# A change to a kernel

A Trainium2 kernel in raw Bass. Each change is traced through the code before it is run; then its result is given, and at the end why.

## The inputs

From the reference program:

~~~python
D_MODEL = 1024
BATCH = 1
SEQ = 256
DEPTH = 2
PLE_DIM = 256
SC_WIDTH = 512
SC_CONV = 3
GLA_HEADS = 4
GLA_DK = 64
GLA_DV = 128
GLA_GATE_RANK = 16
GLA_TAU = 16.0
GLA_CHUNK = 64
MLA_HEADS = 4
MLA_NOPE = 128
MLA_ROPE = 64
MLA_V = 128
MLA_Q_RANK = 256
MLA_KV_RANK = 128
ROPE_THETA = 10000.0
Q_BLOCK = 128
N_GROUPS = 8
EXPERTS_PER_GROUP = 8
N_EXPERTS = N_GROUPS * EXPERTS_PER_GROUP
TOP_K = 2
EXPERT_HIDDEN = 256
MOE_BLOCK = 128
DN_ALPHA = (2 * DEPTH) ** 0.25
DN_BETA = (8 * DEPTH) ** -0.25
LN_EPS = 1e-5
RMS_EPS = 1e-6
GLA_QK = GLA_HEADS * GLA_DK
GLA_VW = GLA_HEADS * GLA_DV
MLA_QK = MLA_NOPE + MLA_ROPE
MLA_VW = MLA_HEADS * MLA_V
IN_SPLIT_SIZES = (SC_WIDTH, SC_WIDTH, SC_WIDTH,
                  GLA_QK, GLA_QK, GLA_VW, GLA_GATE_RANK, GLA_VW,
                  MLA_Q_RANK, MLA_KV_RANK, MLA_ROPE,
                  D_MODEL, D_MODEL, D_MODEL)
BR_WIDTH = SC_WIDTH + GLA_VW + MLA_VW
kernel_name = "hybrid_conv_gla_mla_hmoe_deepnorm"
~~~

The reference program's inputs, by name, type and shape:

~~~text
x: float32 [1, 256, 1024]
p: float32 [2, 1, 256, 256]
positions: int32 [1, 256]
ln0_g: float32 [1024]
ln0_b: float32 [1024]
w_in: float32 [2, 1024, 6608]
w_conv: float32 [2, 3, 512]
w_gla_gate: float32 [2, 16, 256]
b_gla_gate: float32 [2, 256]
gla_norm_g: float32 [2, 128]
mla_q_norm_g: float32 [2, 256]
mla_kv_norm_g: float32 [2, 128]
w_uq: float32 [2, 256, 768]
w_ukv: float32 [2, 128, 1024]
w_br: float32 [2, 1536, 1024]
w_o: float32 [2, 1024, 1024]
ln1_g: float32 [2, 1024]
ln1_b: float32 [2, 1024]
w_grp: float32 [2, 1024, 8]
b_grp: float32 [2, 8]
w_exp: float32 [2, 1024, 8, 8]
b_exp: float32 [2, 8, 8]
w_gate: float32 [2, 64, 1024, 256]
w_up: float32 [2, 64, 1024, 256]
w_down: float32 [2, 64, 256, 1024]
ln2_g: float32 [2, 1024]
ln2_b: float32 [2, 1024]
w_ple_gate: float32 [2, 1024, 1024]
b_ple_gate: float32 [2, 1024]
w_ple_up: float32 [2, 256, 1024]
ln3_g: float32 [2, 1024]
ln3_b: float32 [2, 1024]
~~~

## The kernel

This version passes the check below. Parts that the changes do not touch are left out, as marked.

~~~python
from contextlib import ExitStack
import numpy as np
import concourse.bass as bass
from concourse import mybir
F32 = mybir.dt.float32
I32 = mybir.dt.int32
U32 = mybir.dt.uint32
ALU = mybir.AluOpType
ACT = mybir.ActivationFunctionType
AX = mybir.AxisListType
D, SEQ, DEPTH, PLE = 1024, 256, 2, 256
T, K = SEQ // 128, D // 128
SC, GH, DK, DV, LR, CH = 512, 4, 64, 128, 16, 64
TAU = 16.0
MH, NOPE, ROPE, MV, QR, KVR = 4, 128, 64, 128, 256, 128
NG, EPG, NE, HID = 8, 8, 64, 256
# ... lines 17 to 19 left out
NLG = NG + NE
# ... lines 21 to 27 left out
C_GATE = C_LAT + LAT
RING = 12
SLOT = 2048
GROUPS = NE // 4
OVER = 16
ALLG = GROUPS + OVER // 4
ROUND = 2
# ... lines 35 to 38 left out
BROW = {"a": 0, "b": 1, "c": 2}
# ... lines 40 to 48 left out
assert len(JOBS) % 4 == 0
JOBS_OF = [len([j for j in JOBS[p::4] if j != "none"]) for p in range(4)]
UNITS = ["lat0", "lat1", "gr0", "gr1", "gqk0", "gqk1", "gv0", "gv1", "uq", "ukv", "ab0", "ab1", "ac0", "ac1",
# ... lines 52 to 54 left out
        UNITS += [f"gate_{_b}{_h}0", f"gate_{_b}{_h}1", f"wbr_{_b}{_h}"]
UNITS += ["wo_0", "wo_1", "wo_2", "wo_3", "ln1"]
MOE0 = len(UNITS)
MOE_UNITS = ALLG * 12
TAIL = ["p", "pup", "pgw0", "pgw1", "pgw2", "pgw3", "bple", "ln2", "ln3"]
# ... lines 60 to 66 stand in the diff
    order, last, landings, over_landings, layers = list(range(RING)), {}, {}, {}, []
    last[order[-1]], landings[order[-1]] = 0, 1
    for L in range(DEPTH):
        r = [order[(MOE0 + i) % RING] for i in range(RING)]
        gate = [[EARLY + j for j in range(4)], [r[6], LATE, r[7], r[8]]]
        up = [[EARLY + 4, EARLY + 5, r[0], r[1]], [r[9], r[10], SIG, MERGED]]
        down = [r[2:6], [r[11], XSLOT, r[4], r[5]]]
        slots = [order[q % RING] for q in range(MOE0)]
        for s in range(ALLG):
            slots += gate[s % 2] + up[s % 2] + down[s % 2]
        slots += [r[0], r[1], r[2], r[3], r[6], r[7], r[8], r[9], r[10]]
        prev, land, over = [], [], []
        for i in range(RING, SLOTS):
            last[i] = None
        for q, slot in enumerate(slots):
            prev.append(last.get(slot))
            last[slot] = 1 + L * PER_LAYER + q
            table = over_landings if MOE0 + 12 * MID <= q < MOE0 + 12 * (MID + OVERG) else landings
            table[slot] = table.get(slot, 0) + 1
            land.append(landings.get(slot, 0))
            over.append(over_landings.get(slot, 0))
        carried = order[-1]
        order = [r[4], r[5], r[11], r[0], r[1], r[2], r[3], r[6], r[7], r[8], r[9], r[10]]
        layers.append(dict(slots=slots, prev=prev, land=land, over=over, carried=carried))
# ... lines 91 to 98 stand in the diff
        def sb(name, shape, dt=F32):
            return ctx.enter_context(nc.sbuf_tensor(name, shape, dt))
        def sem(name):
            return ctx.enter_context(nc.semaphore(name))
        ring = sb("ring", [128, RING, SLOT])
        x = sb("x", [128, T, D])
        xT = sb("xT", [128, K, SEQ])
        ident = sb("ident", [128, 128])
        gmask = sb("gmask", [128, 128], I32)
        smask = sb("smask", [128, 128])
        tri = sb("tri", [128, 128])
        ones = sb("ones", [128, 128])
        iota = sb("iota", [128, NE])
        iota32m = sb("iota32m", [128, 7])
        cos = sb("cos", [128, T, ROPE // 2])
        sin = sb("sin", [128, T, ROPE // 2])
        pads = sb("pads", [128, 2560])
# ... lines 116 to 129 stand in the diff
        mv = sb("mv", [128, T, 2])
        rstd = sb("rstd", [128, T])
        NS = 19592
        S = sb("scratch", [128, NS])
        used = [0]
        def area(n):
            o = used[0]
            used[0] += n
            assert used[0] <= NS, used[0]
# ... lines 139 to 149 left out
        merged = v2(oM, K, SEQ)
# ... lines 151 to 183 left out
        assert used[0] == slot0 + 8 * SLOT
# ... lines 185 to 189 left out
        ybT = v2(oK, GH, SEQ)
# ... lines 191 to 196 left out
        glrT = za[0:LR, 0, :]
        gmask_f = qk[:, 0, 0:128]
        used[0] = 0
        Pw = [v2(area(256), T, 128) for _ in range(2)]
        NR = 4 * (ALLG + 1)
        rankx = v2(area(T * NR), T, NR)
        wx = v2(area(T * NR), T, NR)
        nov = v2(area(NE), NE)
        cum = v2(area(NE), NE)
        ov = v2(area(4 * OVER), 4, OVER)
# ... lines 207 to 213 stand in the diff
        PwT = pads[:, 1792:2048]
        Psel = [pads[:, 2048 + 256 * i:2304 + 256 * i].rearrange("p (t n) -> p t n", t=T) for i in range(2)]
        lg = pads[:, 1024:1168].rearrange("p (t n) -> p t n", t=T)
        rt = pads[:, 1168:1296].rearrange("p (t n) -> p t n", t=T)
        asg = pads[:, 1296:1424].rearrange("p (t n) -> p t n", t=T)
        alpha_ident = pads[:, 1424:1552]
        big = [pads[:, 1024 * i:1024 * i + 1024].rearrange("p (a b) -> p a b", a=OVER) for i in range(2)]
        oe = sb("oe", [128, OVER + 1], I32)
        idx = sb("idx", [128, 4, 8], U32)
# ... lines 223 to 226 left out
        ps = ctx.enter_context(nc.psum_tensor("ps", [128, 8, 512], F32))
        full = [sem(f"job_full{p}") for p in range(4)]
        free = [sem(f"job_free{p}") for p in range(4)]
        landed = [sem(f"landed{i}") for i in range(SLOTS)]
        over_landed = [sem(f"over_landed{i}") for i in range(SLOTS)]
        ring_free = sem("ring_free")
# ... lines 233 to 249 left out
        P_ready, gathered, xg_a, xg_d = sem("P_ready"), sem("gathered"), sem("xg_by_act"), sem("xg_by_dve")
        pwt_full, pwt_ready = sem("pwt_full"), sem("pwt_ready")
        h_full, silu_ready, h_ready = sem("h_full"), sem("silu_ready"), sem("h_ready")
        ht_full, ht_ready = sem("ht_full"), sem("ht_ready")
        y_full, y_ready = sem("y_full"), sem("y_ready")
        combined = sem("combined")
# ... lines 256 to 259 left out
        def bank(p, i=0):
# ... lines 261 to 280 left out
        def slot_ap(i):
            if i < RING:
                return ring[:, i, :]
            if i == XSLOT:
                return x.rearrange("p t d -> p (t d)")
            o = slot0 + SLOT * (i - RING)
            return S[:, o:o + SLOT]
        def unit(name, L):
            return slot_ap(PLAN[L]["slots"][unit_pos(name)])
        def wait_unit(eng, name, L):
            q = unit_pos(name)
            eng.wait_ge(landed[PLAN[L]["slots"][q]], 16 * PLAN[L]["land"][q])
        def wait_ln3(eng, L):
            if L:
                wait_unit(eng, "ln3", L - 1)
            else:
                eng.wait_ge(landed[PLAN[0]["carried"]], 16)
        def once(eng, name, L):
            eng.wait_ge(ev[name], L + 1)
        def alone(eng):
            eng.sem_inc(passed, 1)
        class Chain:
            def __init__(self, eng, s):
                self.eng, self.s, self.base, self.c = eng, s, 0, 0
            def link(self, ins):
                self.c += 1
                ins.then_inc(self.s, 1)
                self.eng.wait_ge(self.s, self.base + self.c)
        def xT_turn(L, rnd, t):
            return 6 * L + 2 * rnd + t + 1
        def power(L, what, t=0):
# ... lines 312 to 315 left out
        def _(sp):
            def issue(q, L, src, dst):
                wait_slot(q, L)
                sp.dma_start(dst, src).then_inc(landed[PLAN[L]["slots"][q]], 16)
            def wait_slot(q, L):
                slot, prev = PLAN[L]["slots"][q], PLAN[L]["prev"][q]
                if prev is not None:
                    sp.wait_ge(ring_free, prev + 1)
# ... lines 324 to 326 left out
                elif slot == SIG:
                    sp.wait_ge(sig_used, 4 * L + 4)
                elif slot == MERGED:
                    sp.wait_ge(ring_free, 1 + L * PER_LAYER + unit_pos("wo_3") + 1)
                elif slot >= RING:
                    reader = unit_pos("wbr_b1" if slot == LATE else "gate_c11")
                    sp.wait_ge(ring_free, 1 + L * PER_LAYER + reader + 1)
# ... lines 334 to 338 left out
            def small_loads(L):
                sp.wait_ge(x_ready, 6 * L + 1)
                sp.dma_start(wlr[:, :, :], a["w_in"][L:L + 1, :, C_LR:C_LR + LR]
                               .rearrange("l (k p) n -> p (l k) n", p=128)).then_inc(small, 16)
                sp.dma_start(wgg[:, :], a["w_gla_gate"][L:L + 1, :, :].rearrange("l r n -> (l r) n")).then_inc(small, 16)
                sp.dma_start(gnorm[:, :], a["gla_norm_g"][L:L + 1, :].to_broadcast([128, DV])).then_inc(small, 16)
                sp.dma_start(vec[0:12, :], a["w_conv"][L:L + 1, :, :].rearrange("l k (t p) -> (l k t) p", p=128)).then_inc(small, 16)
                sp.dma_start(vec[12:14, :], a["b_gla_gate"][L:L + 1, :].rearrange("l (t p) -> (l t) p", p=128)).then_inc(small, 16)
                sp.dma_start(vec[14:16, :], a["mla_q_norm_g"][L:L + 1, :].rearrange("l (t p) -> (l t) p", p=128)).then_inc(small, 16)
                sp.dma_start(vec[16:17, :], a["mla_kv_norm_g"][L:L + 1, :]).then_inc(small, 16)
                sp.dma_start(wr[:, :, 0:NG], a["w_grp"][L:L + 1, :, :].rearrange("l (k p) n -> p (l k) n", p=128)).then_inc(small, 16)
                sp.dma_start(wr[:, :, NG:NLG], a["w_exp"][L:L + 1, :, :].rearrange("l (k p) n -> p (l k) n", p=128)).then_inc(small, 16)
                sp.dma_start(br[:, 0:NG], a["b_grp"][L:L + 1, :].to_broadcast([128, NG])).then_inc(small, 16)
                sp.dma_start(br[:, NG:NLG], a["b_exp"][L:L + 1, :].to_broadcast([128, NE])).then_inc(small, 16)
# ... lines 353 to 356 left out
            sp.wait_ge(pre[0], 16)
            for L in range(DEPTH):
                for q, name in enumerate(UNITS):
# ... lines 360 to 369 left out
                    elif name.startswith("gate_"):
                        c0 = C_GATE + D * BROW[name[5]] + 512 * int(name[6])
                        rows_unit(q, L, a["w_in"], 512 * int(name[7]), 4, c0, 512)
# ... lines 373 to 376 left out
                    elif name == "ln1":
                        issue(q, L, a["ln1"][L:L + 1, :, :].rearrange("l g d -> l (g d)")
                              .to_broadcast([128, 2 * D]), slot_ap(PLAN[L]["slots"][q]))
                def load(q, n, experts, arrived, step=None):
                    slot, w = PLAN[L]["slots"][q + n], (a["w_gate"], a["w_up"], a["w_down"])[n // 4]
                    if step is None:
                        wait_slot(q + n, L)
                    else:
                        sp.wait_ge(ring_free, step + (PLAN[L]["prev"][q + n] + 1))
                    alone(sp)
                    src = w[bass.ds(experts[n % 4], 1), :, :]
                    src = src.rearrange("e (p k) n -> p (e k n)", k=K) if n < 8 else \
                        src.rearrange("e (p c) n -> p (e c n)", c=2)
                    sp.dma_start(slot_ap(slot), src).then_inc(arrived[slot], 16)
                def load_group(q, experts, arrived, step=None, part=range(12)):
                    for n in part:
                        load(q, n, experts, arrived, step)
                def experts_of(s, g=None):
                    if g is None:
# ... lines 396 to 411 stand in the diff
                with sp.If(n_over > 0):
                    once(sp, "table_ready", L)
                    alone(sp)
                    with sp.Fori(0, OVERG // 2) as g:
                        for uu in range(2):
                            es = [sp.value_load(oe[0:1, bass.ds(g * 8 + (4 * uu + j), 1)], min_val=0, max_val=NE - 1)
                                  for j in range(4)]
                            load_group(MOE0 + 12 * (MID + uu), [e + L * NE for e in es], over_landed, g * 24)
                with sp.Else():
# ... lines 421 to 428 stand in the diff
                        issue(q, L, a[name][L:L + 1, :, :].rearrange("l g d -> l (g d)")
                              .to_broadcast([128, 2 * D]), slot_ap(PLAN[L]["slots"][q]))
                    elif name == "p":
                        rows_unit(q, L, a["p"], 0, T, 0, PLE)
# ... lines 433 to 436 left out
                    elif name == "bple":
                        issue(q, L, a["b_ple_gate"][L:L + 1, :].to_broadcast([128, D]),
                              slot_ap(PLAN[L]["slots"][q])[:, 0:D])
            for t in range(T):
                sp.wait_ge(xfinal, xT_turn(DEPTH, 0, t))
                sp.dma_start(a["out"][0, 128 * t:128 * t + 128, :], x[:, t, :]).then_inc(out_done, 16)
            sp.wait_ge(out_done, 16 * T)
        @block.gpsimd
        def _(pool):
            for sm in (*free, x_ready):
                pool.sem_inc(sm, 1)
# ... lines 448 to 453 left out
            pool.memset(ident[:, :], 0.0).then_inc(pool_chain, 1)
            pool.wait_ge(pool_chain, 1)
            pool.affine_select(out=ident[:, :], in_=ident[:, :], compare_op=ALU.not_equal, fill=1.0, base=0,
# ... lines 457 to 477 left out
            def rsqrt(out, ms, eps, n):
                pool.tensor_scalar(out, ms, eps, None, ALU.add).then_inc(eps_added, 1)
                pool.wait_ge(eps_added, n)
                pool.tensor_tensor(out, out, minus_half[:, 0:out.shape[1]], ALU.pow).then_inc(power_out, 1)
# ... lines 482 to 486 left out
            for L in range(DEPTH):
# ... lines 488 to 491 left out
                for i in range(3):
                    for t in range(T):
                        rsqrt_of_norm(L, f"ln{i + 1}", t, 6 * L + 2 * i + t + 3)
                    if i == 1 and L + 1 < DEPTH:
                        for t in range(T):
                            wait_full(pool, f"acc{t}", L)
                        pool.memset(pads[:, :], 0.0).then_inc(pads_zero, 1)
        @block.tensor
        def _(pe):
            mm = pe.matmul
# ... lines 502 to 505 left out
            def fm(name, units, L, nk=K, rhs=None, m_of=None):
# ... lines 507 to 512 left out
                for m in range(4):
                    for k in range(nk):
                        ins = mm(out[:, m * SEQ:m * SEQ + SEQ], w[k // per][:, k % per, m * 128:m * 128 + 128],
# ... lines 516 to 520 left out
            def tm_tile(name, units, L, ncols, t):
# ... lines 522 to 526 left out
                for k in range(K):
                    ins = mm(half(name, t)[:, 0:ncols], xT[:, k, 128 * t:128 * t + 128], w[k // 4][:, k % 4, :],
                             start=(k == 0), stop=(k == K - 1))
# ... lines 530 to 538 left out
            def pe_release(n):
                pending[0] += n
            def flush(ins):
                if pending[0]:
                    ins.then_inc(ring_free, pending[0])
# ... lines 544 to 550 stand in the diff
                    start_job(name, L)
                    if n == 0:
                        pe.wait_ge(x_ready, xT_turn(L, rnd, t) + 1)
                    for kk in range(4):
                        k = 4 * n + kk
                        ins = pe.transpose(half(name, 0)[:, kk * 128:kk * 128 + 128],
                                           x[:, t, k * 128:k * 128 + 128], ident[:, :])
# ... lines 558 to 563 left out
            def tm_quarter(name, unit_names, lhsT, L, t, n, between=None):
                start_job(name, L)
                for k in range(K):
# ... lines 567 to 569 left out
                    ins = mm(half(name, 0), lhsT[:, k, 128 * t:128 * t + 128], w[:, k % 2, n * 512:n * 512 + 512],
                             start=(k == 0), stop=(k == K - 1))
                    if k == 0:
                        flush(ins)
                    if between is not None and k == K // 2 - 1:
# ... lines 575 to 578 left out
            pe.transpose(ps[:, 6, 0:16], ln0rows, ident[0:16, 0:16]).then_inc(ln0_full, 1)
            keep_clock(half("xT0_lo", 0).rearrange("p (a n) -> p a n", a=4), IDLE["first LayerNorm"])
            transposes_of_x("xT", 0, 0, 0)
            for L in range(DEPTH):
# ... lines 583 to 628 left out
                first = True
                for h in range(MH):
                    for k in range(2):
                        ins = mm(pair("qn")[:, h * SEQ:h * SEQ + SEQ], wuq[:, k, h, 0:NOPE], cqT[:, k, :],
                                 start=(k == 0), stop=(k == 1))
                        if first:
                            flush(ins)
                            first = False
# ... lines 637 to 798 left out
                def begin_acc(t):
                    start_job(f"acc{t}", L)
                    pe.wait_ge(xfinal, xT_turn(L, 1, t))
                    for n in range(2):
                        ins = mm(half(f"acc{t}", n), alpha_ident, x[:, t, 512 * n:512 * n + 512],
# ... lines 804 to 807 left out
                once(pe, "alpha_ready", L)
# ... lines 809 to 811 left out
                keep_clock(ps[:, 7, :].rearrange("p (a n) -> p a n", a=4), IDLE["second tile"])
# ... lines 813 to 815 left out
                keep_clock(half("rank", 1).rearrange("p (a n) -> p a n", a=4), IDLE["router"])
                once(pe, "asg_ready", L)
                r = half("rank", 0)
                pe_release(1)
                flush(mm(r[:, 0:NE], tri[:, :], asg[:, 0, :], start=True, stop=True))
                mm(r[:, NE:2 * NE], tri[:, :], asg[:, 1, :], start=True, stop=False)
                mm(r[:, NE:2 * NE], ones[:, :], asg[:, 0, :], start=False, stop=True)
                mm(r[:, 2 * NE:3 * NE], ones[:, :], asg[:, 0, :], start=True, stop=False)
                ins = mm(r[:, 2 * NE:3 * NE], ones[:, :], asg[:, 1, :], start=False, stop=True)
                end_job("rank", ins)
                wait_read(pe, "logit1", L)
# ... lines 827 to 888 stand in the diff
                    if ends:
# ... lines 890 to 911 stand in the diff
                    pin = unit("p", L)[:, 0:T * PLE].rearrange("p (t n) -> p t n", t=T)
                    for i in range(2):
                        for t in range(T):
# ... lines 915 to 925 stand in the diff
                    w = unit("pup", L).rearrange("p (k n) -> p k n", k=2)
                    for k in range(2):
                        ins = mm(half(f"pu{n}", t), pT[:, k, 128 * t:128 * t + 128],
                                 w[:, k, n * 512:n * 512 + 512], start=(k == 0), stop=(k == 1))
                    if t == T - 1:
# ... lines 931 to 951 left out
        def _(act):
            ch = Chain(act, act_chain)
            link = ch.link
            def done(name, ins):
# ... lines 956 to 964 left out
            act.dma_start(slot_ap(PLAN[0]["carried"]), a["ln0"].rearrange("g d -> (g d)").unsqueeze(0).to_broadcast([128, 2 * D])
                          ).then_inc(landed[PLAN[0]["carried"]], 16)
# ... lines 967 to 979 left out
            for L in range(DEPTH):
# ... lines 981 to 1032 left out
                for t in range(T):
                    for h in range(GH):
                        i = 40 + 4 * t + h
                        ins = act.activation(junk[:, 4 * t + h, :], half("glao", t)[:, h * 128:h * 128 + 128], ACT.Square,
                                             scale=DV ** -0.5, accum_out=st[:, i:i + 1])
# ... lines 1038 to 1040 left out
                once(act, "ya_ready", L)
                for b in BRANCHES:
                    for h in range(2):
# ... lines 1044 to 1049 left out
                        done(name, act.activation(sig[n % 2].rearrange("p a n -> p (a n)"), pair(name), ACT.Sigmoid))
# ... lines 1051 to 1053 left out
                act.mul(alpha_ident, ident[:, :], ALPHA).then_inc(ev["alpha_ready"], 1)
                xT_low("x1T", L, 0, vecT[:, 17:33])
                def permuted(t):
                    wait_full(act, f"logit{t}", L)
                    act.wait_ge(xfinal, xT_turn(L, 1, t))
                    return act.copy(xT[:, :, 128 * t:128 * t + 128], x[:, t, :].rearrange("p (q k) -> p k q", k=K))
                xT_low("x1T", L, 1, vecT[:, 17:33])
                permuted(0)
                permuted(1).then_inc(ev["xp_ready"], 1)
                once(act, "gmax_ready", L)
                for t in range(T):
                    ins = act.activation(rt[:, t, 40:48], lg[:, t, 0:NG], ACT.Exp, bias=rt[:, t, 16:17],
                                         accum_out=rt[:, t, 17:18])
# ... lines 1067 to 1095 stand in the diff
                copy_out("pu1", L, pus[:, 1, :, :].rearrange("p t n -> p (t n)"), pair("pu1"))
                xT_low("x2T", L, 1, vecT[:, 33:49])
                for t in range(T):
                    for n in range(2):
                        if (t, n) == (1, 1) and L + 1 < DEPTH:
# ... lines 1101 to 1104 left out
        def _(dve):
            ch = Chain(dve, dve_chain)
            link = ch.link
            def done(name, ins):
# ... lines 1109 to 1145 left out
            dve.tensor_copy(lnT[:, :], ps[:, 6, 0:16]).then_inc(lnT_ready, 1)
# ... lines 1147 to 1168 left out
            for L in range(DEPTH):
# ... lines 1170 to 1218 left out
                last = bcum.rearrange("p i (c n) -> p i c n", c=4)[:, :, :, 63]
# ... lines 1220 to 1410 left out
                for t in range(T):
                    dve.tensor_scalar(wx[:, t, 0:NE], iota[:, :], rt[:, t, 25:26], rt[:, t, 23:24], ALU.is_equal, ALU.mult)
# ... lines 1413 to 1415 left out
                link(dve.tensor_tensor(wx[:, :, 0:NE], wx[:, :, 0:NE], big[0][:, 0:2, :], ALU.add))
                wait_full(dve, "rank", L)
                rk = half("rank", 0)
                dve.scalar_tensor_tensor(rankx[:, :, 0:NE], rk[:, 0:2 * NE].rearrange("p (t e) -> p t e", t=2), 1.0,
                                         asg, ALU.add, ALU.mult)
                ins = dve.tensor_copy(cnt, rk[:, 2 * NE:3 * NE])
                done("rank", ins)
                wait_read(dve, "rank", L)
                dve.memset(rankx[:, :, NE + OVER:NR], -1.0)
                dve.memset(wx[:, :, NE + OVER:NR], 0.0)
                link(dve.tensor_scalar(rankx[:, :, 0:NE], rankx[:, :, 0:NE], 1.0, None, ALU.subtract))
                def build_P(col, pb):
                    iota_b = iota[:, 0:32].unsqueeze(1).to_broadcast([128, 4, 32])
                    for t in range(T):
                        o = Psel[pb][:, t, :].rearrange("p (j r) -> p j r", j=4)
                        ins = dve.tensor_tensor(o, rankx[:, t, col].unsqueeze(2).to_broadcast([128, 4, 32]), iota_b,
                                                ALU.is_equal)
                    link(ins)
                    for t in range(T):
                        ins = dve.tensor_tensor(Pw[pb][:, t, :].rearrange("p (j r) -> p j r", j=4),
                                                Psel[pb][:, t, :].rearrange("p (j r) -> p j r", j=4),
# ... lines 1437 to 1442 stand in the diff
                link(dve.tensor_reduce(cum[:, 0:1], nov, AX.X, ALU.add))
                signal("over_ready", dve.tensor_copy(oe[:, OVER:OVER + 1], cum[:, 0:1]))
                def table():
                    i16 = iota[:, 0:OVER].unsqueeze(2).to_broadcast([128, OVER, NE])
                    def over_e(ap):
                        return ap.unsqueeze(1).to_broadcast([128, OVER, NE])
                    link(dve.tensor_tensor_scan(cum, ones[:, 0:NE], nov, 0.0, ALU.mult, ALU.add))
# ... lines 1450 to 1453 left out
                    link(dve.tensor_tensor(ov[:, 2, :], iota[:, 0:OVER], ov[:, 1, :], ALU.subtract))
                    link(dve.tensor_scalar(ov[:, 2, :], ov[:, 2, :], 1.0, 32.0, ALU.add, ALU.mult))
                    signal("table_ready", dve.tensor_scalar(oe[:, 0:OVER], ov[:, 0, :], float(NE - 1), None, ALU.min))
                    link(dve.tensor_tensor(big[0], over_e(iota[:, :]),
                                           ov[:, 0, :].unsqueeze(2).to_broadcast([128, OVER, NE]), ALU.is_equal))
                    for t in range(T):
                        link(dve.tensor_tensor(big[1], big[0], over_e(rankx[:, t, 0:NE]), ALU.mult))
                        link(dve.tensor_reduce(rankx[:, t, NE:NE + OVER], big[1], AX.X, ALU.add))
                        dve.tensor_tensor(rankx[:, t, NE:NE + OVER], rankx[:, t, NE:NE + OVER], ov[:, 2, :],
# ... lines 1463 to 1486 stand in the diff
                    dve.wait_ge(combined, L * (ALLG - 1) + MID)
                    table()
                    alone(dve)
# ... lines 1490 to 1497 stand in the diff
                    for sm, n in ((P_ready, 1), (xg_d, 1), (pwt_ready, 1), (h_ready, 1), (dve_chain, OVER_LINKS)):
                        dve.sem_inc(sm, n * OVERG)
# ... lines 1500 to 1508 stand in the diff
                        link(dve.bn_stats(st6[:, t, h, :], half(f"acc{t}", h)))
                    moments(t)
                for t in range(T):
                    dve.wait_ge(power_out, power(L, "ln2", t))
# ... lines 1513 to 1516 left out
                    dve.sem_inc(free[job(f"acc{t}")[0]], 1)
# ... lines 1518 to 1524 left out
                def ple(t, n):
                    o, name = slice(512 * n, 512 * n + 512), f"pg{t}{n}"
                    wait_full(dve, name, L)
                    done(name, dve.tensor_tensor(pgs[:, n, t, :], half(name, 0), unit("bple", L)[:, o], ALU.add))
# ... lines 1529 to 1532 left out
                last = L + 1 == DEPTH
# ... lines 1534 to 1573 left out
~~~

## The check

Each version is built for the chip and then run in the instruction-level simulator with its race detector on. The run must end, and the outputs must be finite and agree with the reference within bounds. A version can fail by a data race, a semaphore race, a deadlock, NaN or inf, wrong values, a read of memory that it has not written, or a refusal by the build. The simulator fills memory that was never written with NaN and refuses most reads of bytes that still belong to an earlier tile.

## Change 1, to the kernel above

~~~diff
--- before.py
+++ after.py
@@ -60,7 +60,7 @@
 TAIL0 = MOE0 + MOE_UNITS
 PER_LAYER = TAIL0 + len(TAIL)
 OVERG = OVER // 4
-MID = GROUPS - ROUND
+MID = GROUPS // 2
 SIG, MERGED, EARLY, LATE, XSLOT = RING + 1, RING, RING + 2, RING + 8, RING + 9
 SLOTS = RING + 10
 def plan():
@@ -91,8 +91,10 @@
     return layers
 PLAN = plan()
 SMALL_LOADS = 14
-IDLE = {"first LayerNorm": 6, "second tile": 1, "router": 2, "first P": 1, "hidden": 4, "second LayerNorm": 6}
+IDLE = {"first LayerNorm": 6, "second tile": 1, "router": 2, "first P": 1, "last up": 8, "second LayerNorm": 6}
 ROUND_LINKS, OVER_LINKS, TABLE_LINKS = ROUND, 1, 15
+SECTIONS = ((0, 0), (MID, MID + OVERG))
+PAIRS = (MID - 2) // 2
 def build(nc, a):
     ctx = ExitStack()
     with ctx:
@@ -116,14 +118,15 @@
         qpad = pads[:, 0:1024].rearrange("p (h n) -> p h n", h=GH)
         ATm = pads[:, 1024:2048].rearrange("p (t h n) -> p t h n", t=T, h=GH)
         krp = pads[:, 2048:2560].rearrange("p (t i n) -> p t i n", t=T, i=2)
-        wlr = sb("wlr", [128, K, LR])
-        wgg = sb("wgg", [LR, GH * DK])
-        gnorm = sb("gnorm", [128, DV])
-        vec = sb("vec", [65, 128])
+        mats = sb("mats", [128, 1288])
+        wlr = mats[:, 0:128].rearrange("p (k n) -> p k n", k=K)
+        gnorm = mats[:, 128:256]
+        wr = mats[:, 256:832].rearrange("p (k n) -> p k n", k=K)
+        br = mats[:, 832:904]
+        wgg = mats[0:LR, 904:1160]
+        vec = mats[0:65, 1160:1288]
         vecT = sb("vecT", [128, 65])
         lnT = sb("lnT", [128, 16])
-        wr = sb("wr", [128, K, NLG])
-        br = sb("br", [128, NLG])
         st = sb("st", [128, 64])
         minus_half = sb("minus_half", [128, 8])
         st6 = sb("st6", [128, T, 2, 6])
@@ -207,7 +210,7 @@
         cnt = v2(area(NE), NE)
         assert used[0] <= slot0
         xgT = pads[:, 0:1024].rearrange("p (k n) -> p k n", k=K)
-        ysb = pads[:, 0:1024]
+        ysb = mats[:, 0:1024]
         silu = pads[:, 1024:1280]
         hperm = pads[:, 1280:1536].rearrange("p (c n) -> p c n", c=2)
         hT = pads[:, 1536:1792].rearrange("p (c n) -> p c n", c=2)
@@ -396,16 +399,19 @@
                         return [L * NE + 4 * s + j for j in range(4)]
                     return [g * 8 + (L * NE + 4 * s + j) for j in range(4)]
                 GATE_UP, DOWN_LO, DOWN_HI = range(8), range(8, 10), range(10, 12)
-                load_group(MOE0, experts_of(0), landed)
-                load_group(MOE0 + 12, experts_of(1), landed, None, GATE_UP)
-                load_group(MOE0 + 12, experts_of(1), landed, None, DOWN_LO)
-                with sp.Fori(0, (MID - 2) // 2) as g:
-                    for uu in range(2):
-                        two, one = 2 + uu, 1 + uu
-                        load_group(MOE0 + 12 * two, experts_of(two, g), landed, g * 24, GATE_UP)
-                        load_group(MOE0 + 12 * one, experts_of(one, g), landed, g * 24, DOWN_HI)
-                        load_group(MOE0 + 12 * two, experts_of(two, g), landed, g * 24, DOWN_LO)
-                load_group(MOE0 + 12 * (MID - 1), experts_of(MID - 1), landed, None, DOWN_HI)
+                def load_section(m, s, pairs):
+                    load_group(MOE0 + 12 * s, experts_of(m), landed)
+                    load_group(MOE0 + 12 * (s + 1), experts_of(m + 1), landed, None, GATE_UP)
+                    load_group(MOE0 + 12 * (s + 1), experts_of(m + 1), landed, None, DOWN_LO)
+                    with sp.Fori(0, pairs) as g:
+                        for uu in range(2):
+                            two, one = 2 + uu, 1 + uu
+                            load_group(MOE0 + 12 * (s + two), experts_of(m + two, g), landed, g * 24, GATE_UP)
+                            load_group(MOE0 + 12 * (s + one), experts_of(m + one, g), landed, g * 24, DOWN_HI)
+                            load_group(MOE0 + 12 * (s + two), experts_of(m + two, g), landed, g * 24, DOWN_LO)
+                    done = 2 * pairs + 1
+                    load_group(MOE0 + 12 * (s + done), experts_of(m + done), landed, None, DOWN_HI)
+                load_section(*SECTIONS[0], PAIRS)
                 once(sp, "over_ready", L)
                 alone(sp)
                 n_over = sp.value_load(oe[0:1, OVER:OVER + 1], min_val=0, max_val=OVER)
@@ -421,8 +427,9 @@
                     sp.sem_inc(ring_free, 12 * OVERG)
                     for q in range(MOE0 + 12 * MID, MOE0 + 12 * (MID + OVERG)):
                         sp.sem_inc(over_landed[PLAN[L]["slots"][q]], 16)
-                for s in range(MID, GROUPS):
-                    load_group(MOE0 + 12 * (s + OVERG), experts_of(s), landed)
+                load_section(*SECTIONS[1], PAIRS - 1)
+                for m in range(GROUPS - 2, GROUPS):
+                    load_group(MOE0 + 12 * (m + OVERG), experts_of(m), landed)
                 for i, name in enumerate(TAIL):
                     q = TAIL0 + i
                     if name in ("ln2", "ln3"):
@@ -544,7 +551,7 @@
                     pending[0] = 0
             def keep_clock(out, n):
                 for _ in range(n):
-                    mm(out, ident[:, :], ident[:, :].unsqueeze(1).to_broadcast([128, 4, 128]), start=True, stop=True)
+                    mm(out, ident[:, :], ident[:, :].unsqueeze(1).to_broadcast([128, out.shape[1], 128]), start=True, stop=True)
             def transposes_of_x(prefix, rnd, L, t):
                 for n, part in enumerate(("lo", "hi")):
                     name = f"{prefix}{t}_{part}"
@@ -827,62 +834,69 @@
                 wait_read(pe, "rank", L)
                 keep_clock(ps[:, 0, :].rearrange("p (a n) -> p a n", a=4), IDLE["first P"])
                 once(pe, "xp_ready", L)
-                def group(s, pb, p_count, q0, arrived, count, step=0, idle=0, ends=False, beside=None):
-                    def wslot(n):
-                        q = q0 + n
-                        turn = 16 * PLAN[L][count][q]
-                        slot = PLAN[L]["slots"][q]
-                        pe.wait_ge(arrived[slot], turn if isinstance(step, int) else step * (16 if n < 10 else 32) + turn)
-                        return slot_ap(slot)
-                    pe.wait_ge(P_ready, p_count)
+                def slot_of(s, n, arrived, count, step):
+                    q = MOE0 + 12 * s + n
+                    turn = 16 * PLAN[L][count][q]
+                    slot = PLAN[L]["slots"][q]
+                    pe.wait_ge(arrived[slot], turn if isinstance(step, int) else step * (16 if n < 10 else 32) + turn)
+                    return slot_ap(slot)
+                def gather(c, pb):
+                    pe.wait_ge(P_ready, c)
                     for k in range(K):
                         for t in range(T):
                             ins = mm(ps[:, k // 4, (k % 4) * 128:(k % 4) * 128 + 128], xT[:, k, 128 * t:128 * t + 128],
                                      Psel[pb][:, t, :], start=(t == 0), stop=(t == T - 1))
                     ins.then_inc(gathered, 1)
-                    for t in range(T):
-                        ins = pe.transpose(ps[:, 3, 256 + 128 * t:384 + 128 * t], Pw[pb][:, t, :], ident[:, :])
-                    ins.then_inc(pwt_full, 1)
-                    pe.wait_ge(xg_a, s + 1)
-                    pe.wait_ge(xg_d, s + 1)
+                def gather_taken(c):
+                    pe.wait_ge(xg_a, c)
+                    pe.wait_ge(xg_d, c)
+                def gate_up(s, arrived, count, step=0, first=False, idle=0):
                     for i in range(2):
-                        w = [wslot(4 * i + j).rearrange("p (k n) -> p k n", k=K) for j in range(4)]
+                        w = [slot_of(s, 4 * i + j, arrived, count, step).rearrange("p (k n) -> p k n", k=K)
+                             for j in range(4)]
                         for k in range(K):
                             for j in range(4):
                                 ins = mm(ps[32 * j:32 * j + 32, 2, i * 256:i * 256 + 256],
                                          xgT[:, k, 32 * j:32 * j + 32], w[j][:, k, :],
                                          start=(k == 0), stop=(k == K - 1))
+                                if i == 0 and k == 0 and j == 0 and not first:
+                                    ins.then_inc(ring_free, 1)
                                 if i == 1 and k == K - 1 and j == 2:
                                     ins.then_inc(ring_free, 3)
                         if i == 0:
                             ins.then_inc(ring_free, 4)
+                            keep_clock(ps[:, 3, 0:256].rearrange("p (a n) -> p a n", a=2), idle)
                     ins.then_inc(h_full, 1)
-                    pe.wait_ge(h_ready, s + 1)
-                    for c in range(2):
-                        ins = pe.transpose(ps[:, 3, 128 * c:128 * c + 128], hperm[:, c, :], ident[:, :])
-                        if c == 0:
+                def hidden_transposes(c):
+                    pe.wait_ge(h_ready, c)
+                    for cc in range(2):
+                        ins = pe.transpose(ps[:, 3, 128 * cc:128 * cc + 128], hperm[:, cc, :], ident[:, :])
+                        if cc == 0:
                             ins.then_inc(ring_free, 1)
                     ins.then_inc(ht_full, 1)
-                    keep_clock(ps[:, 0, :].rearrange("p (a n) -> p a n", a=4), idle)
-                    pe.wait_ge(ht_ready, s + 1)
-                    w = [wslot(8 + j).rearrange("p (c n) -> p c n", c=2) for j in range(4)]
+                def weight_transposes(c, pb):
+                    pe.wait_ge(ht_ready, c)
+                    for t in range(T):
+                        ins = pe.transpose(ps[:, 3, 256 + 128 * t:384 + 128 * t], Pw[pb][:, t, :], ident[:, :])
+                    ins.then_inc(pwt_full, 1)
+                def down(s, arrived, count, step=0):
+                    w = [slot_of(s, 8 + j, arrived, count, step).rearrange("p (c n) -> p c n", c=2) for j in range(4)]
                     for n in range(2):
-                        for c in range(2):
+                        for cc in range(2):
                             for j in range(4):
-                                ins = mm(ps[32 * j:32 * j + 32, n, :], hT[:, c, 32 * j:32 * j + 32],
-                                         w[j][:, c, n * 512:n * 512 + 512], start=(c == 0), stop=(c == 1))
-                                if n == 1 and c == 1 and j == 2:
+                                ins = mm(ps[32 * j:32 * j + 32, n, :], hT[:, cc, 32 * j:32 * j + 32],
+                                         w[j][:, cc, n * 512:n * 512 + 512], start=(cc == 0), stop=(cc == 1))
+                                if n == 1 and cc == 1 and j == 2:
                                     ins.then_inc(ring_free, 3)
                     ins.then_inc(y_full, 1)
-                    pe.wait_ge(pwt_ready, s + 1)
-                    if beside is not None:
-                        beside()
-                    pe.wait_ge(y_ready, s + 1)
+                def combine(c, alone_behind=False, ends=False):
+                    pe.wait_ge(y_ready, c)
+                    pe.wait_ge(pwt_ready, c)
                     for t in range(T):
                         for n in range(2):
                             ins = mm(half(f"acc{t}", n), PwT[:, 128 * t:128 * t + 128],
                                      ysb[:, n * 512:n * 512 + 512], start=False, stop=True, skip_group_check=True)
-                            if t == 0 and n == 0:
+                            if alone_behind and t == 0 and n == 0:
                                 ins.then_inc(ring_free, 1)
                         if t == 0 and ends:
                             end_job("acc0", ins)
@@ -890,22 +904,6 @@
                         end_job("acc1", ins)
                     else:
                         ins.then_inc(combined, 1)
-                with pe.Fori(0, MID // 2) as g:
-                    for uu in range(2):
-                        group(g * 2 + (L * ALLG + uu), uu, g * 2 + (L * ALLG + uu + 1), MOE0 + 12 * uu,
-                              landed, "land", step=g)
-                once(pe, "over_ready", L)
-                alone(pe)
-                n_over = pe.value_load(oe[0:1, OVER:OVER + 1], min_val=0, max_val=OVER)
-                with pe.If(n_over > 0):
-                    with pe.Fori(0, OVERG // 2) as g:
-                        for uu in range(2):
-                            group(g * 2 + (L * ALLG + MID + uu), 1, g * 2 + (L * ALLG + MID + uu + 2),
-                                  MOE0 + 12 * (MID + uu), over_landed, "over", step=g)
-                with pe.Else():
-                    pe.drain()
-                    for sm in (gathered, pwt_full, h_full, ht_full, y_full, combined):
-                        pe.sem_inc(sm, OVERG)
                 def p_transposes():
                     start_job("pTr", L)
                     wait_unit(pe, "p", L)
@@ -915,11 +913,52 @@
                             o = i * SEQ + t * 128
                             ins = pe.transpose(pair("pTr")[:, o:o + 128], pin[:, t, i * 128:i * 128 + 128], ident[:, :])
                     end_job("pTr", ins)
-                for m in range(MID, GROUPS - 1):
-                    group(L * ALLG + m + OVERG, m % 2, L * ALLG + m + OVERG + 1, MOE0 + 12 * (m + OVERG), landed, "land")
-                m = GROUPS - 1
-                group(L * ALLG + m + OVERG, m % 2, L * ALLG + m + OVERG + 1, MOE0 + 12 * (m + OVERG), landed, "land",
-                      idle=IDLE["hidden"], ends=True, beside=p_transposes)
+                def section(s0, ends):
+                    c0 = L * ALLG + s0
+                    def turn(uu, c, step, idle=0):
+                        gather(c + 2, (uu + 1) % 2)
+                        hidden_transposes(c + 1)
+                        gather_taken(c + 2)
+                        weight_transposes(c + 1, uu % 2)
+                        down(s0 + uu, landed, "land", step)
+                        if idle:
+                            pe.wait_ge(pwt_ready, c + 1)
+                        gate_up(s0 + uu + 1, landed, "land", step, idle=idle)
+                        combine(c + 1)
+                    gather(c0 + 1, 0)
+                    gather_taken(c0 + 1)
+                    gate_up(s0, landed, "land", first=True)
+                    with pe.Fori(0, PAIRS) as g:
+                        for uu in range(2):
+                            turn(uu, g * 2 + (c0 + uu), g)
+                    turn(MID - 2, c0 + MID - 2, 0, IDLE["last up"] if ends else 0)
+                    hidden_transposes(c0 + MID)
+                    weight_transposes(c0 + MID, 1)
+                    down(s0 + MID - 1, landed, "land")
+                    if ends:
+                        pe.wait_ge(pwt_ready, c0 + MID)
+                        p_transposes()
+                    combine(c0 + MID, True, ends)
+                section(0, False)
+                once(pe, "over_ready", L)
+                alone(pe)
+                n_over = pe.value_load(oe[0:1, OVER:OVER + 1], min_val=0, max_val=OVER)
+                with pe.If(n_over > 0):
+                    with pe.Fori(0, OVERG // 2) as g:
+                        for uu in range(2):
+                            c = g * 2 + (L * ALLG + MID + uu + 1)
+                            gather(c, 0)
+                            gather_taken(c)
+                            gate_up(MID + uu, over_landed, "over", g, first=True)
+                            hidden_transposes(c)
+                            weight_transposes(c, 0)
+                            down(MID + uu, over_landed, "over", g)
+                            combine(c, True)
+                with pe.Else():
+                    pe.drain()
+                    for sm in (gathered, pwt_full, h_full, ht_full, y_full, combined):
+                        pe.sem_inc(sm, OVERG)
+                section(MID + OVERG, True)
                 def ple_up(n, t):
                     if t == 0:
                         start_job(f"pu{n}", L)
@@ -1067,29 +1106,45 @@
                 ins.then_inc(ev["gexp_ready"], 1)
                 once(act, "dtop_ready", L)
                 act.activation(rt[:, :, 19:20], rt[:, :, 18:19], ACT.Exp).then_inc(ev["etop_ready"], 1)
-                def group(s):
-                    act.wait_ge(gathered, s + 1)
+                def take_gather(c):
+                    act.wait_ge(gathered, c)
                     act.copy(xgT[:, 0:4, :].rearrange("p k n -> p (k n)"), ps[:, 0, :]).then_inc(xg_a, 1)
-                    act.wait_ge(h_full, s + 1)
+                def take_silu(c):
+                    act.wait_ge(h_full, c)
                     act.activation(silu, ps[:, 2, 0:256], ACT.Silu).then_inc(silu_ready, 1)
-                    act.wait_ge(ht_full, s + 1)
+                def take_hidden(c):
+                    act.wait_ge(ht_full, c)
                     act.copy(hT.rearrange("p c n -> p (c n)"), ps[:, 3, 0:256]).then_inc(ht_ready, 1)
-                    act.wait_ge(y_full, s + 1)
+                def take_down(c):
+                    act.wait_ge(y_full, c)
                     act.copy(ysb, ps[:, 0:2, :].rearrange("p a n -> p (a n)")).then_inc(y_ready, 1)
-                with act.Fori(0, MID) as g:
-                    group(g + L * ALLG)
+                def section(s0):
+                    c0 = L * ALLG + s0
+                    take_gather(c0 + 1)
+                    with act.Fori(0, MID - 1) as g:
+                        take_silu(g + (c0 + 1))
+                        take_gather(g + (c0 + 2))
+                        take_hidden(g + (c0 + 1))
+                        take_down(g + (c0 + 1))
+                    take_silu(c0 + MID)
+                    take_hidden(c0 + MID)
+                    take_down(c0 + MID)
+                section(0)
                 once(act, "over_ready", L)
                 alone(act)
                 n_over = act.value_load(oe[0:1, OVER:OVER + 1], min_val=0, max_val=OVER)
                 with act.If(n_over > 0):
                     with act.Fori(0, OVERG) as g:
-                        group(g + (L * ALLG + MID))
+                        c = g + (L * ALLG + MID + 1)
+                        take_gather(c)
+                        take_silu(c)
+                        take_hidden(c)
+                        take_down(c)
                 with act.Else():
                     act.drain()
                     for sm in (xg_a, silu_ready, ht_ready, y_ready):
                         act.sem_inc(sm, OVERG)
-                for m in range(MID, GROUPS):
-                    group(L * ALLG + m + OVERG)
+                section(MID + OVERG)
                 copy_out("pTr", L, pT.rearrange("p a n -> p (a n)"), pair("pTr")[:, 0:512])
                 copy_out("pu0", L, pus[:, 0, :, :].rearrange("p t n -> p (t n)"), pair("pu0"))
                 xT_low("x2T", L, 0, vecT[:, 33:49])
@@ -1437,6 +1492,7 @@
                                                 wx[:, t, col].unsqueeze(2).to_broadcast([128, 4, 32]), ALU.mult)
                     ins.then_inc(P_ready, 1)
                 build_P(slice(0, 4), 0)
+                build_P(slice(4, 8), 1)
                 link(dve.tensor_scalar(nov, cnt, 32.0, None, ALU.is_gt))
                 for m in range(2, 8):
                     link(dve.scalar_tensor_tensor(nov, cnt, 32.0 * m, nov, ALU.is_gt, ALU.add))
@@ -1463,24 +1519,38 @@
                                           ALU.subtract)
                         link(dve.tensor_tensor(big[1], big[0], over_e(wx[:, t, 0:NE]), ALU.mult))
                         link(dve.tensor_reduce(wx[:, t, NE:NE + OVER], big[1], AX.X, ALU.add))
-                def group(s, next_P):
-                    dve.wait_ge(gathered, s + 1)
+                def take_gather(c):
+                    dve.wait_ge(gathered, c)
                     dve.tensor_copy(xgT[:, 4:8, :].rearrange("p k n -> p (k n)"), ps[:, 1, :]).then_inc(xg_d, 1)
-                    dve.wait_ge(pwt_full, s + 1)
-                    dve.tensor_copy(PwT, ps[:, 3, 256:512]).then_inc(pwt_ready, 1)
-                    dve.wait_ge(silu_ready, s + 1)
+                def take_hidden(c):
+                    dve.wait_ge(silu_ready, c)
                     dve.tensor_tensor(hperm.rearrange("p c q -> p q c"), silu.rearrange("p (q c) -> p q c", c=2),
                                       ps[:, 2, 256:512].rearrange("p (q c) -> p q c", c=2), ALU.mult).then_inc(h_ready, 1)
-                    next_P()
+                def take_PwT(c):
+                    dve.wait_ge(pwt_full, c)
+                    dve.tensor_copy(PwT, ps[:, 3, 256:512]).then_inc(pwt_ready, 1)
+                def section(s0, m0):
+                    c0 = L * ALLG + s0
+                    take_gather(c0 + 1)
+                    begun = ch.base + ch.c
+                    alone(dve)
+                    with dve.Fori(0, PAIRS) as g:
+                        ch.base, ch.c = g * ROUND_LINKS + begun, 0
+                        for uu in range(ROUND):
+                            c = g * ROUND + (c0 + uu + 1)
+                            take_hidden(c)
+                            take_gather(c + 1)
+                            take_PwT(c)
+                            build_P(bass.ds(g * (4 * ROUND) + 4 * (m0 + uu + 2), 4), uu)
+                        assert ch.c == ROUND_LINKS
+                    ch.base, ch.c = begun + PAIRS * ROUND_LINKS, 0
+                    take_hidden(c0 + MID - 1)
+                    take_gather(c0 + MID)
+                    take_PwT(c0 + MID - 1)
+                    take_hidden(c0 + MID)
+                    take_PwT(c0 + MID)
+                section(0, 0)
                 start = ch.base + ch.c
-                alone(dve)
-                with dve.Fori(0, MID // ROUND) as g:
-                    ch.base, ch.c = g * ROUND_LINKS + start, 0
-                    for uu in range(ROUND):
-                        group(g * ROUND + (L * ALLG + uu),
-                              lambda: build_P(bass.ds(g * (4 * ROUND) + 4 * (uu + 1), 4), (uu + 1) % 2))
-                    assert ch.c == ROUND_LINKS
-                start += (MID // ROUND) * ROUND_LINKS
                 n_over = dve.value_load(oe[0:1, OVER:OVER + 1], min_val=0, max_val=OVER)
                 with dve.If(n_over > 0):
                     ch.base, ch.c = start, 0
@@ -1490,8 +1560,11 @@
                     assert ch.c == TABLE_LINKS
                     with dve.Fori(0, OVERG) as g:
                         ch.base, ch.c = g * OVER_LINKS + (start + TABLE_LINKS), 0
-                        build_P(bass.ds(g * 4 + NE, 4), 1)
-                        group(g + (L * ALLG + MID), lambda: None)
+                        c = g + (L * ALLG + MID + 1)
+                        build_P(bass.ds(g * 4 + NE, 4), 0)
+                        take_gather(c)
+                        take_hidden(c)
+                        take_PwT(c)
                         assert ch.c == OVER_LINKS
                 with dve.Else():
                     dve.drain()
@@ -1500,9 +1573,9 @@
                     dve.sem_inc(dve_chain, TABLE_LINKS)
                     dve.sem_inc(ev["table_ready"], 1)
                 ch.base, ch.c = start + TABLE_LINKS + OVERG * OVER_LINKS, 0
-                for m in range(MID, GROUPS):
-                    next_P = (lambda: build_P(slice(4 * m + 4, 4 * m + 8), (m + 1) % 2)) if m + 1 < GROUPS else (lambda: None)
-                    group(L * ALLG + m + OVERG, next_P)
+                build_P(slice(4 * MID, 4 * MID + 4), 0)
+                build_P(slice(4 * MID + 4, 4 * MID + 8), 1)
+                section(MID + OVERG, MID)
                 for t in range(T):
                     wait_full(dve, f"acc{t}", L)
                     for h in range(2):
~~~

### Trace

1. Hunks in order.
- `MID` goes from 14 to 8, with `OVERG` 4, `ALLG` 20 and `GROUPS` 16.
- `IDLE` swaps "hidden" for "last up". `SECTIONS` is ((0,0),(8,12)) and `PAIRS` is 3.
- Six small SBUF tensors become views of `mats`.
- `ysb` moves from `pads[:, 0:1024]` to `mats[:, 0:1024]`.
- SP: `load_section` runs for both sections, with two plain groups at the end.
- `keep_clock` takes its middle dim from `out.shape[1]`.
- PE: `group` is split and pipelined. Banks 0/1 hold gather and down, bank 2 gate/up, bank 3 hT and PwT.
- ACT and DVE are split the same way. A second `build_P` runs up front, and the overflow path uses buffer 0.

2. `mats` layout: 128+128+576+72 = 904, wgg 904:1160, vec 1160:1288. Bytes: 1288·4 = 5152. The old tensors were 512+1024+512+512+2304+288 = 5152, so there is no growth. All views start at partition 0.

3. `ysb` covers wlr, gnorm, wr, br and most of wgg, but not vec. Could a layer's weights be overwritten before use? The first `act.copy(ysb, ...)` waits `y_full`, which follows the gather's `P_ready`. That follows routing, which consumed the logits made from wr and br; the branch weights come earlier still. Could layer 1's DMAs hit `ysb` too early? `small_loads(1)` waits `x_ready >= 7`. PE waits `xT_turn(0,2,1)+1 = 7` before transposing the second x2 tile, so 7 means that tile is written. DVE writes it after `acc1` is full, and `end_job("acc1", ins)` sits on the last combine, the last reader of `ysb`. Ordered.

4. PE trip g=0, uu=0, L=0 (c=0): `gather(2,1)`, `hidden_transposes(1)`, `gather_taken(2)`, `weight_transposes(1,0)`, `down(0)`, `gate_up(1)`, `combine(1)`. ACT: gather 1, then silu 1, gather 2, hidden 1, down 1. DVE: gather 1, then hidden 1, gather 2, PwT 1, build P for group 2. Is there a cycle? Silu 1 needs `h_full` 1, issued before the loop. Hidden 1 needs only silu 1. `xg_a` and `xg_d` 2 need gather 2, already issued. `ht_ready` 1 follows ACT's gather 2. PwT 1 follows `pwt_full` 1. No cycle.

5. P supply. `P_ready` is 2 after the two initial builds. The uu=1 turn gathers with count 3, built in DVE's first trip after `take_PwT(1)`; PE issued `pwt_full` 1 in turn 0. In the middle trip g=1 DVE builds columns 16 and 20, groups 4 and 5. In the last, g=2, groups 6 and 7. `turn(6, 6, 0)` gathers with count 8 from buffer 1, which is group 7. DVE's tail does hidden 7, gather 8, PwT 7, hidden 8, PwT 8. ACT's seven trips plus tail also reach 8. Counts agree.

6. Does `build_P` overwrite a P still being read? Group 2 goes to buffer 0. Its last readers are gather 1 and `weight_transposes(1,0)`, and `take_PwT(1)` waited `pwt_full` 1. The Trainium skill's TensorE page says matmuls complete in program order, so both are finished.

7. SBUF handoffs. xgT for gather 2 is written after `gathered` 2, which follows gate_up 1 on PE. silu and hperm are rewritten only after `h_full` 2, behind `hidden_transposes(1)` with its `h_ready` wait. hT, ysb and PwT are rewritten after the next `ht_full`, `y_full` and `pwt_full`, each behind its PE reader. silu and hperm overlay lg, rt and asg; the routing that reads those precedes `P_ready`.

8. PSUM banks; the skill's PSUM page forbids two engines on one bank and quadrant even at disjoint columns.
- Banks 0/1: `down` follows `gather_taken`, and the next gather follows `y_ready` in the earlier combine.
- Bank 2: ACT's silu precedes DVE through `silu_ready`; the next gate_up follows `h_ready`.
- Bank 3: weight transposes follow ACT's `ht_ready`; the next hidden transposes follow `pwt_ready` in `combine`.
- `keep_clock` in the last turn has its own `pwt_ready` wait, and ACT's read is already done. Its [128,2,128] shapes match, and `ins` is not replaced by it.
- `p_transposes` again follows a `pwt_ready` wait.

9. `ring_free`: per group 4+3+1+3 = 11, plus one on the next gate_up's first matmul, or on the combine of the section's last group or of an overflow group. Total 12, in unit order. No instruction carries two of these.

10. Loads. Even and odd groups share r4 and r5 for down units 10 and 11. `DOWN_HI` of group 1 waits for group 0's twelfth count, on gate_up(1)'s first matmul. Is that blocked? Group 1's gates were issued earlier, so no. Trips g=0..2 load up to group 7, then `done = 7` supplies its last half. Section 1 with two pairs loads 12 to 17 completely, then 18 and 19. `DOWN_HI` of 18 needs gate_up(18) to start, and its gates precede it in SP's order. PE's 16 per pair for n<10 and 32 for the shared slots match the landings.

11. Skipped overflow. SP adds 48 to `ring_free` while PE may still be in group 7. Does that free a slot early? Group 12's even slots have prev in group 10; subtracting 48 gives group 6, the real last user. Shared r4 and r5 give group 7. Exact. `landed` skips overflow groups, so group 12 continues the count. The other engines drain before their increments, and later waits start at c0+13.

12. Taken overflow. DVE waits `combined >= L*19+8`, matching eight combines; then `table()` may overwrite pads 0:2048. Section 1 has not prefetched. Buffer 0 builds follow `take_PwT` of the former user. The overflow orders agree on PE, ACT and DVE. Per layer `combined` is 8+4+7 = 19 and `P_ready` 8+4+8 = 20.

13. DVE chain: three trips of two links equal `PAIRS*ROUND_LINKS` = 6; overflow adds 15+4 on either branch. The two section 1 builds then advance `ch.c` before `begun` is taken. The largest dynamic P column in the section loops is 16+4·11 = 60, ending at 64, in range.

14. Left out: the bodies of `start_job` and `end_job`, the XSLOT wait and the caller of `small_loads`. Their first MoE uses keep their place. No printed line yields a fault. The riskiest new access is `ysb` over the weights in `mats`; `sp.wait_ge(x_ready, 6 * L + 1)` closes its far end. Next is the early bank 0/1 gather, closed by `pe.wait_ge(y_ready, c)`. The forecast is a pass.

Verdict before the run: it passes the check (chance of passing: 85 in 100).

### Result

The version passed the check. It also gave the right result on a Trainium2 chip.

## Why change 1 passed

A near version failed with a data race:

~~~text
PsumBankConflict: PSUM bank conflict (core 0): Activation READ(ps) and the earlier PE WRITE(ps) both use PSUM bank 3, partitions 0-31, and nothing orders them: the earlier instruction is PE instruction #789 and engine Activation is only synchronized with PE instructions through #787.
Prior Instruction I-3275 :  PE Matmult out=[dt.float32@ps_set+1920:[[4096, 128], [1, 128]]] in=[dt.float32@ident_set:[[128, 128], [1, 128]], dt.float32@scratch_set+128:[[19592, 128], [1, 128]]] start_tensor_calc=True stop_tensor_calc=True is_transpose=True tile_size=(128, 128) tile_position=(0, 0)  update:S[pwt_full]++1
[cut]
~~~

From that version to this one (the hunks that bear on the fault; one other is left out):

~~~diff
--- before.py
+++ after.py
@@ -875,9 +875,10 @@
                             ins.then_inc(ring_free, 1)
                     ins.then_inc(ht_full, 1)
+                def weight_transposes(c, pb):
+                    pe.wait_ge(ht_ready, c)
                     for t in range(T):
                         ins = pe.transpose(ps[:, 3, 256 + 128 * t:384 + 128 * t], Pw[pb][:, t, :], ident[:, :])
                     ins.then_inc(pwt_full, 1)
-                def down(s, c, arrived, count, step=0):
-                    pe.wait_ge(ht_ready, c)
+                def down(s, arrived, count, step=0):
                     w = [slot_of(s, 8 + j, arrived, count, step).rearrange("p (c n) -> p c n", c=2) for j in range(4)]
                     for n in range(2):
@@ -917,7 +918,10 @@
                     def turn(uu, c, step, idle=0):
                         gather(c + 2, (uu + 1) % 2)
-                        hidden_transposes(c + 1, uu % 2)
+                        hidden_transposes(c + 1)
                         gather_taken(c + 2)
-                        down(s0 + uu, c + 1, landed, "land", step)
+                        weight_transposes(c + 1, uu % 2)
+                        down(s0 + uu, landed, "land", step)
+                        if idle:
+                            pe.wait_ge(pwt_ready, c + 1)
                         gate_up(s0 + uu + 1, landed, "land", step, idle=idle)
                         combine(c + 1)
@@ -929,6 +933,7 @@
                             turn(uu, g * 2 + (c0 + uu), g)
                     turn(MID - 2, c0 + MID - 2, 0, IDLE["last up"] if ends else 0)
-                    hidden_transposes(c0 + MID, 1)
-                    down(s0 + MID - 1, c0 + MID, landed, "land")
+                    hidden_transposes(c0 + MID)
+                    weight_transposes(c0 + MID, 1)
+                    down(s0 + MID - 1, landed, "land")
                     if ends:
                         pe.wait_ge(pwt_ready, c0 + MID)
@@ -946,6 +951,7 @@
                             gather_taken(c)
                             gate_up(MID + uu, over_landed, "over", g, first=True)
-                            hidden_transposes(c, 0)
-                            down(MID + uu, c, over_landed, "over", g)
+                            hidden_transposes(c)
+                            weight_transposes(c, 0)
+                            down(MID + uu, over_landed, "over", g)
                             combine(c, True)
                 with pe.Else():
~~~

Bank 3 is the tightest place. `hidden_transposes` writes its columns 0:256, and ACT copies those into `hT`. The weight transposes write columns 256:512 of the same bank, and DVE copies those into `PwT`.

The kernel stays right by `pe.wait_ge(ht_ready, c)` at the head of `weight_transposes`: ACT's copy has finished before PE writes the bank again.

The near version ran the weight transposes straight after `ins.then_inc(ht_full, 1)`, with the `ht_ready` wait only later, in `down`. Its message shows a PE transpose at `ps_set+1920`. Bank 3 starts at 1536, so this is column 384, the t=1 transpose of `Pw[0]` (`scratch_set+128`). Activation was synchronized only through #787, likely the transpose carrying `ht_full`, and the write is #789. The ACT instruction is cut; likely it is the `hT` copy.

The columns are disjoint. The deciding rule is that two engines may not touch one bank and quadrant at once, even at other columns; the Trainium skill's PSUM page states it, and the message agrees.

The same change gave `keep_clock` in bank 3 its own guard, `pe.wait_ge(pwt_ready, c + 1)` under `if idle:`, against DVE's `PwT` read. No run printed here lacks that guard alone: not run.

The trace in hindsight. The forecast was right. Step 8 decided it: "weight transposes follow ACT's `ht_ready`" names the order whose absence broke the near version.

Step 3 is false in "most of wgg": `ysb` ends at 1024 and `wgg` is 904:1160, so 120 of 256 columns are covered. Step 7's "follows gate_up 1 on PE" holds only if gate_up is counted from one, as gather is there: gather 2 follows `gate_up(s0, ...)`, which is `gate_up(0)`; `gate_up(1)` comes later in that turn. Step 11's "c0+13" holds only for section 0's `c0`: in section 1 `c0` is `L * ALLG + s0` with `s0` 12, so its first waits are at `c0 + 1`.

Step 3's claim that DVE writes the second x2 tile after `acc1` and step 14's list rested on left-out lines. The pass settles those doubts for the simulator, and the chip run gave the right result.

To carry over. When a PE loop is re-pipelined so that two producers share a PSUM bank at different columns, check each new PE write against the other engine's still-pending read of that bank, not against the columns.
